# A change to a kernel

A Trainium2 kernel in Tile for eight cores. Each change is traced through the code before it is run; then its result is given, and at the end why.

## The inputs

From the reference program:

~~~python
D_MODEL = 2048
BATCH = 1
SEQ = 256
DEPTH = 1
PLE_DIM = 256
CONV_WIDTH = D_MODEL // 2
CONV_K = 3
HG_DK = 128
HG_DV = 128
HG_HEADS = (D_MODEL // 2) // HG_DV
CHUNK = 32
D_FF = ((8 * D_MODEL // 3 + 127) // 128) * 128
LN_EPS = 1e-5
RMS_EPS = 1e-6
ALPHA = (2.0 * DEPTH) ** 0.25
BETA = (8.0 * DEPTH) ** -0.25
MIX_SIZES = (CONV_WIDTH,) * 3 + (HG_HEADS * HG_DK,) * 2 + (HG_HEADS * HG_DV,) * 2 + (D_MODEL,) * 2
MIX_COLS = sum(MIX_SIZES)
kernel_name = "hybrid_conv_hgrn2_macaron_deepnorm"
_drawn_inputs = setup_float32
def setup_float32(seed: int = 0) -> dict:
    key = jax.random.key(0)
    ks = jax.random.split(key, 18)
    nrm = lambda k, shape, scale: jax.random.normal(k, shape, jnp.float32) * scale
    L = DEPTH
    return {
        "x": nrm(ks[0], (BATCH, SEQ, D_MODEL), 1.0),
        "p": nrm(ks[1], (L, BATCH, SEQ, PLE_DIM), 1.0),
        "ln_g": 1.0 + nrm(ks[2], (L, 4, D_MODEL), 0.02),
        "ln_b": nrm(ks[3], (L, 4, D_MODEL), 0.02),
        "ffn1_w_in": nrm(ks[4], (L, D_MODEL, 2 * D_FF), D_MODEL ** -0.5),
        "ffn1_w_out": nrm(ks[5], (L, D_FF, D_MODEL), BETA * D_FF ** -0.5),
        "mix_w_in": nrm(ks[6], (L, D_MODEL, MIX_COLS), D_MODEL ** -0.5),
        "conv_w": nrm(ks[7], (L, CONV_K, CONV_WIDTH), CONV_K ** -0.5),
        "hg_lower_bound": nrm(ks[8], (L + 1, HG_HEADS * HG_DK), 0.1),
        "hg_norm_w": 1.0 + nrm(ks[9], (L, HG_DV), 0.02),
        "branch_w_conv": nrm(ks[10], (L, CONV_WIDTH, D_MODEL), BETA * CONV_WIDTH ** -0.5),
        "branch_w_hgrn": nrm(ks[11], (L, HG_HEADS * HG_DV, D_MODEL), BETA * (HG_HEADS * HG_DV) ** -0.5),
        "mix_w_out": nrm(ks[12], (L, D_MODEL, D_MODEL), BETA * D_MODEL ** -0.5),
        "ffn2_w_in": nrm(ks[13], (L, D_MODEL, 2 * D_FF), D_MODEL ** -0.5),
        "ffn2_w_out": nrm(ks[14], (L, D_FF, D_MODEL), BETA * D_FF ** -0.5),
        "ple_w_gate": nrm(ks[15], (L, D_MODEL, D_MODEL), D_MODEL ** -0.5),
        "ple_w_proj": nrm(ks[16], (L, PLE_DIM, D_MODEL), BETA * PLE_DIM ** -0.5),
    }
def setup_float32(seed=0):
    import zlib
    import numpy as np
    out = dict(_drawn_inputs(seed))
    spreads = {}
    factors = {'hg_lower_bound': 8.0, 'hg_norm_w': 8.0}
    for name, (base, spread) in spreads.items():
        noise = np.random.default_rng([zlib.crc32(name.encode()), seed]).standard_normal(out[name].shape)
        drawn = base * np.exp(spread * noise) if base else spread * noise
        out[name] = __import__('jax').numpy.asarray(drawn.astype(out[name].dtype))
    for name, factor in factors.items():
        out[name] = (out[name] * factor).astype(out[name].dtype)
    return out
def setup_inputs():
    return {k: jnp.asarray(v).astype(jnp.bfloat16) for k, v in setup_float32(0).items()}
~~~

## The kernel

This version passes the check below.

~~~python
import numpy as np
import ml_dtypes
from concourse import mybir
import concourse.bass as bass
from concourse.kernels.custom_comms import mesh
S8 = ("core_a", "core_b", "hbm")
RG = [list(range(8))]
BF = mybir.dt.bfloat16
I32 = mybir.dt.int32
F32 = mybir.dt.float32
ACT = mybir.ActivationFunctionType
ALU = mybir.AluOpType
AX = mybir.AxisListType.X
ET = mybir.EngineType
ALPHA = 2.0 ** 0.25
LN_EPS = 1e-5
RMS_EPS = 1e-6
FF = 688
KT = [128, 128, 128, 128, 128, 48]
def input_shard_spec():
    return {
        "ffn1_w_out": (None, S8, None),
        "ffn2_w_out": (None, S8, None),
        "conv_w": (None, None, S8),
        "hg_lower_bound": (None, S8),
        "branch_w_conv": (None, None, S8),
        "branch_w_hgrn": (None, None, S8),
        "mix_w_out": (None, S8, None),
        "ple_w_gate": (None, None, S8),
        "ple_w_proj": (None, None, S8),
    }
def _masks():
    s = np.arange(128)[:, None]
    t = np.arange(128)[None, :]
    out = np.zeros((128, 8, 128), np.float32)
    for l in range(7):
        m = 64 >> l
        out[:, l] = (s // (2 * m) == t // (2 * m)) & ((s // m) % 2 == 0) & ((t // m) % 2 == 1)
    out[:, 7] = s == t
    return out
def kernel(tc, ins, outs):
    nc = tc.nc
    PE, V, A, G, SP = nc.tensor, nc.vector, nc.scalar, nc.gpsimd, nc.sync
    pid = nc.sync.partition_id()
    pidv = nc.vector.partition_id()
    sync_dep = mybir.DependencyInfo(mybir.DependencyClass.Sync, mybir.DependencyReason.DATA)
    masks_np = _masks().reshape(128, 1024).astype(ml_dtypes.bfloat16)
    ident_np = np.eye(128, dtype=np.float32).astype(ml_dtypes.bfloat16)
    masks_d = nc.inline_tensor(masks_np, name="gla_masks")
    ident_d = nc.inline_tensor(ident_np, name="ident_tbl")
    with tc.sbuf_pool(name="wts", bufs=1) as wp, tc.sbuf_pool(name="acts", bufs=1) as ap, \
            tc.sbuf_pool(name="work", bufs=2) as wk, tc.sbuf_pool(name="work1", bufs=1) as w1, \
            tc.psum_pool(name="ps", bufs=1) as pp, \
            tc.manual_schedule(engines={ET.PE, ET.DVE, ET.Activation, ET.Pool, ET.SP}):
        def bank(n, dt=F32):
            return pp.tile([128, 512 if dt == F32 else 1024], dt, name=f"bank{n}", tag=f"bank{n}")
        issued = []
        window = [1600000]
        def wload(out, in_, nbytes):
            i = SP.dma_start(out=out, in_=in_)
            acc = 0
            for prev, n in reversed(issued):
                acc += n
                if acc + nbytes > window[0]:
                    tc.add_manual_dep(i.ins, prev.ins.name, sync_dep, reason="load window")
                    break
            issued.append((i, nbytes))
        x_d = ins["x"][0]
        xraw = [ap.tile([128, 2048], BF, name=f"xraw{h}", tag=f"xraw{h}") for h in range(2)]
        for c in range(2):
            wload(xraw[0][:, c * 1024:(c + 1) * 1024], x_d[0:128, c * 1024:(c + 1) * 1024], 128 * 2048)
        ident = ap.tile([128, 128], BF, name="ident")
        A.dma_start(out=ident[:], in_=ident_d[:, :])
        onesr = ap.tile([128, 128], BF, name="onesr")
        V.memset(onesr[:], 1.0 / 128.0)
        wins = [wp.tile([128, 1408], BF, name=f"win{k}") for k in range(16)]
        for t in wins:
            V.memset(t[:, 1392:1408], 0.0)
        wtail = wp.tile([128, 2048], BF, name="wtail")
        V.memset(wtail[:], 0.0)
        hTs = [ap.tile([128, 6, 128], BF, name=f"hT{h}") for h in range(2)]
        for t in hTs:
            V.memset(t[64:128, 5, :], 0.0)
        masks = ap.tile([128, 8, 128], BF, name="masks")
        raws = [ap.tile([64, 128], BF, name=f"raw_{key}") for key in ("ln_g", "ln_b")]
        craw = ap.tile([6, 128], BF, name="craw")
        praw = ap.tile([128, 2, 256], BF, name="praw")
        def load_small():
            for key, raw in zip(("ln_g", "ln_b"), raws):
                wload(raw[:], ins[key][0].rearrange("l (j p) -> (l j) p", p=128), 20000)
            wload(craw[0:3, :], ins["conv_w"][0], 10000)
            wload(craw[3:5, :], ins["hg_lower_bound"][:, :], 10000)
            wload(craw[5:6, :], ins["hg_norm_w"][:, :], 10000)
        def load_small2():
            wload(praw[:], ins["p"][0, 0].rearrange("(h t) c -> t h c", h=2), 128 * 1024)
        def load_ffn(n, otags):
            w_in = ins[f"ffn{n}_w_in"][0]
            w_out = ins[f"ffn{n}_w_out"][0]
            wout = []
            for k in range(16):
                t = wins[k]
                if n == 1 and k == 2:
                    wload(xraw[1][:], x_d[128:256, :], 128 * 4096)
                wload(t[:, 0:704], w_in[k * 128:(k + 1) * 128, bass.ds(pid * FF, 704)], 128 * 1408)
                wload(t[:, 704:1392], w_in[k * 128:(k + 1) * 128, 5504:11008][:, bass.ds(pid * FF, FF)], 128 * 1376)
            for k in range(6):
                t = wtail if k == 5 else wp.tile([128, 2048], BF, name=f"wout{n}_{k}", tag=otags[k])
                if n == 1 and k == 2:
                    load_small()
                for c in range(1 if k == 5 else 2):
                    w = 2048 if k == 5 else 1024
                    wload(t[:KT[k], c * w:(c + 1) * w], w_out[k * 128:k * 128 + KT[k], c * w:(c + 1) * w], KT[k] * w * 2)
                wout.append(t)
            return wins, wout
        def load_mix():
            w = ins["mix_w_in"][0]
            res = {}
            secs = w[:, 0:7168].rearrange("p (s n) -> p s n", s=7)
            for nm, lo, hi in (("hg", 3, 7), ("cv", 0, 3), ("gt", 0, 2)):
                ts = []
                for k in range(16):
                    if k % 4 == 0:
                        c = 128 * (hi - lo) if nm != "gt" else 512
                        t = wp.tile([128, 4, c], BF, name=f"mix_{nm}{k // 4}", tag=f"mix_{nm}{k // 4}")
                    if nm == "gt":
                        if k % 4 == 0:
                            for a in range(2):
                                src = w[k * 128:(k + 4) * 128, 7168 + 2048 * a:9216 + 2048 * a][:, bass.ds(pid * 256, 256)]
                                wload(t[:, :, a * 256:(a + 1) * 256], src.rearrange("(k p) b -> p k b", p=128), 256 * 1024)
                    else:
                        src = secs[k * 128:(k + 1) * 128, lo:hi, bass.ds(pid * 128, 128)]
                        wload(t[:, k % 4, :].rearrange("p (a b) -> p a b", a=hi - lo), src, 128 * c * 4)
                    ts.append(t[:, k % 4, :])
                res[nm] = ts
                if nm == "hg":
                    wload(masks[:].rearrange("p a b -> p (a b)"), masks_d[:, :], 128 * 2048)
            return res
        def load_rows(key, nk, cols, tag):
            per = 2048 // cols
            ts = []
            for i in range((nk + per - 1) // per):
                n = min(per, nk)
                t = wp.tile([128, n, cols], BF, name=f"w_{key}{i}", tag=tag[i])
                if n > 1:
                    for c in range(0, n, n // 2):
                        r0 = (i * per + c) * 128
                        wload(t[:, c:c + n // 2], ins[key][0, r0:r0 + n * 64, :].rearrange("(k p) n -> p k n", p=128), n * 64 * cols * 2)
                else:
                    for c in range(0, cols, cols // 2):
                        wload(t[:, 0, c:c + cols // 2], ins[key][0, i * 128:(i + 1) * 128, c:c + cols // 2], 64 * cols * 2)
                ts += [t[:, k, :] for k in range(n)]
            return ts
        def mm(dst, lhsT, rhs, start, stop):
            PE.matmul(dst, lhsT, rhs, start=start, stop=stop)
        def a2a(h, send, recv):
            mesh.tile_mesh_alltoall_device(tc, recv, send, replica_groups=RG, stream=f"s{h}")
        def allgather(h, dst, mine, pat="R p f -> S p R f"):
            mesh.tile_mesh_allgather_device(tc, dst, mine, pat, replica_groups=RG, stream=f"s{h}")
        def ffn_k(h, banks, k, x, ms=range(11)):
            for m in ms:
                bk = banks[m // 4]
                mm(bk[:, (m % 4) * 128:(m % 4 + 1) * 128], wins[k][:, m * 128:(m + 1) * 128], x(k),
                   k == 0 and m % 4 == 0, k == 15 and m in (3, 7, 10))
        def ffn_end(h, banks, k0, x):
            for ms in (range(0, 4), range(4, 8), range(8, 11)):
                for k in range(k0, 16):
                    ffn_k(h, banks, k, x, ms)
        def ffn_act(h, banks):
            hT = hTs[h]
            sa = w1.tile([128, 6, 128], F32, name="sa", tag="D")
            v3 = lambda t: t.rearrange("p (a b) -> p a b", b=128)
            A.activation(sa[:, 0:4, :].rearrange("p a b -> p (a b)"), banks[0][:], ACT.Silu)
            A.activation(sa[:, 4, :], banks[1][:, 0:128], ACT.Silu)
            A.activation(sa[0:64, 5, :], banks[1][0:64, 128:256], ACT.Silu)
            V.tensor_mul(hT[0:64, 0:3, :], sa[0:64, 0:3, :], v3(banks[1][64:128, 128:512]))
            V.tensor_mul(hT[64:128, 0:2, :], sa[64:128, 0:2, :], v3(banks[1][0:64, 256:512]))
            V.tensor_mul(hT[0:64, 3:6, :], sa[0:64, 3:6, :], v3(banks[2][64:128, 0:384]))
            V.tensor_mul(hT[64:128, 2:5, :], sa[64:128, 2:5, :], v3(banks[2][0:64, 0:384]))
        def down_q(h, q, send, lhs, rhs, nk, engs, bn, scale=None):
            b = bank(bn)
            for k in range(nk):
                for j in range(4):
                    mm(b[:, j * 128:(j + 1) * 128], lhs(k, q * 4 + j), rhs(k), k == 0 and j == 0, k == nk - 1 and j == 3)
            dst = send[:, :, q * 4:(q + 1) * 4, :].rearrange("p s j t -> p j s t")
            src = b[:].rearrange("p (j s t) -> p j s t", j=4, s=8)
            if engs[q] == "v":
                if scale is None:
                    V.tensor_copy(dst, src)
                else:
                    V.tensor_scalar(dst, src, scale, None, op0=ALU.mult)
            else:
                A.activation(dst, src, ACT.Copy, scale=1.0 if scale is None else scale)
        def ffn_down_q(h, q, send, w, engs, bn):
            down_q(h, q, send, lambda k, j: w[1][k][:, j * 128:(j + 1) * 128], lambda k: hTs[h][:, k, :], 6, engs, bn)
        recvs = [ap.tile([128, 8, 256], BF, name=f"recv{h}") for h in range(2)]
        xalls = [ap.tile([128, 8, 256], BF, name=f"xall{h}") for h in range(2)]
        yalls = [ap.tile([128, 8, 256], BF, name=f"yall{h}", tag=f"yall{h}") for h in range(0)]
        def new_send():
            return wk.tile([128, 8, 16, 16], BF, name="send", tag="send")
        def rs(h, send):
            a2a(h, send[:].rearrange("p s j t -> p s (j t)"), recvs[h][:])
        def ln_sum(h, pe=None):
            if pe is not None:
                r0 = bank(pe)[:, 0:256]
                for r in range(8):
                    mm(r0, ident[:], recvs[h][:, r, :], r == 0, r == 7)
                return r0
            rv = recvs[h][:].rearrange("p r f -> p (r f)")
            r2 = w1.tile([128, 1024], BF, name="r2", tag="r2")
            V.tensor_add(r2[:], rv[:, 0:1024], rv[:, 1024:2048])
            r1 = w1.tile([128, 512], BF, name="r1", tag="SM")
            V.tensor_add(r1[:], r2[:, 0:512], r2[:, 512:1024])
            r0 = w1.tile([128, 256], F32, name="r0")
            V.tensor_add(r0[:], r1[:, 0:256], r1[:, 256:512])
            return r0[:]
        def ln_y(r0, scale, axh):
            y = wk.tile([128, 2, 256], F32, name="y")
            V.scalar_tensor_tensor(y[:, 0, :], r0, scale, axh[:].rearrange("p j t -> p (j t)"), op0=ALU.mult, op1=ALU.add)
            return y
        def ln_stats(h, y, act=False):
            st = wk.tile([128, 2, 16], F32, name="st")
            yr = y[:].rearrange("p a (j t) -> p a t j", j=16)
            if act:
                A.activation(y[:, 1, :], y[:, 0, :], ACT.Square)
                V.tensor_reduce(st[:, 0, :], yr[:, 0], op=ALU.add, axis=AX)
                V.tensor_reduce(st[:, 1, :], yr[:, 1], op=ALU.add, axis=AX)
            else:
                V.tensor_mul(y[:, 1, :], y[:, 0, :], y[:, 0, :])
                V.tensor_reduce(st[:], yr, op=ALU.add, axis=AX)
            return st
        def ln_mm(st, bn):
            b = bank(bn)
            PE.matmul(b[:, 0:32], onesd[:], st[:].rearrange("p a t -> p (a t)"), start=True, stop=True)
            return b
        bc = lambda v: v.unsqueeze(1).to_broadcast([128, 16, 16])
        bj = lambda v: v.unsqueeze(2).to_broadcast([128, 16, 16])
        def ln_head(y, b):
            s2 = wk.tile([128, 4, 16], F32, name="s2")
            mean, v_, r_, t_ = (s2[:, i, :] for i in range(4))
            V.tensor_copy(mean, b[:, 0:16])
            V.scalar_tensor_tensor(t_, b[:, 0:16], -1.0, mean, op0=ALU.mult, op1=ALU.mult)
            V.tensor_add(v_, b[:, 16:32], t_)
            A.activation(r_, v_, ACT.Abs_reciprocal_sqrt, bias=epsl[:])
            return mean, r_
        def ln_mid(y, mr, li):
            yn = wk.tile([128, 16, 16], F32, name="yn")
            V.tensor_sub(yn[:], y[:, 0, :].rearrange("p (j t) -> p j t", j=16), bc(mr[0]))
            V.tensor_mul(yn[:], yn[:], bj(lng[:, li, :]))
            return yn
        def ln_tail(yn, mr, li):
            V.tensor_mul(yn[:], yn[:], bc(mr[1]))
            yb = wk.tile([128, 16, 16], BF, name="yb")
            dst = yb[:].rearrange("p t j -> p j t") if li == 2 else yb[:]
            V.tensor_tensor(dst, yn[:], bj(lnb[:, li, :]), op=ALU.add)
            return yb
        def ln_apply(h, y, b, li):
            mr = ln_head(y, b)
            yn = ln_mid(y, mr, li)
            return ln_tail(yn, mr, li), yn
        def ln_resid(h, yn, li):
            a = ap.tile([128, 16, 16], F32, name=f"ax{li}_{h}", tag=f"axn{h}{li % 2}")
            V.scalar_tensor_tensor(a[:], yn[:], ALPHA, bj(lnba[:, li, :]), op0=ALU.mult, op1=ALU.add)
            return a
        def ln_finish(h, y, b, li):
            yb, yn = ln_apply(h, y, b, li)
            allgather(h, xalls[h][:], yb[:].rearrange("p j t -> p (j t)"))
            return ln_resid(h, yn, li) if li < 2 else None
        xf = [lambda j, h=h: xalls[h][:, :, j * 16:(j + 1) * 16] for h in range(2)]
        ffn1 = load_ffn(1, [f"wout{k}" for k in range(5)])
        def warm(n, bn):
            b = bank(bn)
            for _ in range(n):
                PE.matmul(b[:, 0:128], onesr[:], onesr[:], start=True, stop=True)
        warm(28, 5)
        xT = [ap.tile([128, 16, 128], BF, name=f"xT{h}", tag=f"yall{h}") for h in range(2)]
        def x_transpose(h):
            for q in range(2):
                b = bank(6 + q, BF)
                for j in range(8):
                    PE.transpose(b[:, j * 128:(j + 1) * 128], xraw[h][:, (q * 8 + j) * 128:(q * 8 + j + 1) * 128], ident[:])
                dst = xT[h][:, q * 8:(q + 1) * 8, :].rearrange("p a b -> p (a b)")
                (V.tensor_copy if q == 0 else A.copy)(dst, b[:])
        x0 = [lambda j, h=h: xT[h][:, j, :] for h in range(2)]
        x_transpose(0)
        bks = [[bank(3 * h + i) for i in range(3)] for h in range(2)]
        sends = [new_send(), None]
        def down_ko(send, w, k, dbk):
            for j in range(16):
                mm(dbk[j // 4][:, (j % 4) * 128:(j % 4 + 1) * 128], w[1][k][:, j * 128:(j + 1) * 128], hTs[0][:, k, :],
                   k == 0 and j % 4 == 0, k == 5 and j % 4 == 3)
        BK = (2, 3, 5, 7, 9, 12, 14)
        for step in range(16):
            if step < 14:
                ffn_k(0, bks[0], step, x0[0])
            elif step == 14:
                ffn_end(0, bks[0], 14, x0[0])
            if step == 1:
                warm(12, 5)
                x_transpose(1)
            if step in BK:
                ffn_k(1, bks[1], BK.index(step), x0[1])
        ffn_act(0, bks[0])
        ffn_k(1, bks[1], 7, x0[1])
        dbk = [bank(n) for n in (0, 1, 2, 6)]
        for k in range(6):
            down_ko(sends[0], ffn1, k, dbk)
            if k < 3:
                ffn_k(1, bks[1], 8 + k, x0[1])
        for q in range(4):
            dst = sends[0][:, :, q * 4:(q + 1) * 4, :].rearrange("p s j t -> p j s t")
            (V.tensor_copy if q % 2 == 0 else A.copy)(dst, dbk[q][:].rearrange("p (j s t) -> p j s t", j=4, s=8))
        rs(0, sends[0])
        cst = ap.tile([128, 8], F32, name="cst")
        lng = ap.tile([128, 4, 16], F32, name="lng")
        lnb = ap.tile([128, 4, 16], F32, name="lnb")
        lnba = ap.tile([128, 4, 16], F32, name="lnba")
        lbt = ap.tile([128, 6], F32, name="lbt")
        normw = cst[:, 5:6]
        fA, fB, lbn = lbt[:, 2:3], lbt[:, 3:4], lbt[:, 4:5]
        epsr = ap.tile([128, 1], F32, name="epsr")
        V.memset(epsr[:], RMS_EPS)
        epsl = ap.tile([128, 1], F32, name="epsl")
        V.memset(epsl[:], LN_EPS)
        scr = ap.tile([128, 1], F32, name="scr")
        def act_set(fn):
            A.activation(scr[:], epsr[:], fn)
        SILU, RSQ = ACT.Silu, ACT.Abs_reciprocal_sqrt
        onesd = ap.tile([128, 128], F32, name="onesd")
        V.memset(onesd[:], 1.0 / 2048.0)
        axs = [ap.tile([128, 16, 16], F32, name=f"ax0_{h}", tag=f"axn{h}1") for h in range(2)]
        def prep_consts():
            b = bank(7, BF)
            b2 = b[:, 512:1024]
            for i, raw in enumerate(raws):
                PE.transpose(b2[:, i * 64:(i + 1) * 64], raw[:], ident[:64, :64])
            PE.transpose(b2[:, 128:134], craw[:], ident[:6, :6])
            for h in range(2):
                V.tensor_scalar(axs[h][:], xT[h][:, :, bass.ds(pidv * 16, 16)], ALPHA, None, op0=ALU.mult)
            for i, dst in enumerate((lng, lnb)):
                V.tensor_copy(dst[:].rearrange("p a b -> p (a b)"), b2[:, i * 64:(i + 1) * 64])
            V.tensor_copy(cst[:, 0:6], b2[:, 128:134])
            V.tensor_scalar(lnba[:], lnb[:], ALPHA, None, op0=ALU.mult)
            V.tensor_sub(lbt[:, 0:1], cst[:, 3:4], cst[:, 4:5])
            A.activation(lbt[:, 1:2], lbt[:, 0:1], ACT.Tanh, scale=0.5)
            V.tensor_scalar(lbt[:, 2:3], lbt[:, 1:2], 0.25, 0.75, op0=ALU.mult, op1=ALU.add)
            V.tensor_scalar(lbt[:, 3:4], lbt[:, 1:2], -0.25, 0.25, op0=ALU.mult, op1=ALU.add)
            V.tensor_scalar(lbt[:, 4:5], lbt[:, 1:2], 0.25, -0.25, op0=ALU.mult, op1=ALU.add)
        prep_consts()
        ffn_k(1, bks[1], 11, x0[1])
        ffn_end(1, bks[1], 12, x0[1])
        r0 = ln_sum(0, pe=7)
        ffn_act(1, bks[1])
        y0 = ln_y(r0, 0.5, axs[0])
        st0 = ln_stats(0, y0)
        act_set(RSQ)
        sends[1] = new_send()
        ax1 = [None, None]
        for q in range(4):
            ffn_down_q(1, q, sends[1], ffn1, "aaaa", (0, 1, 2, 6)[q])
            if q == 0:
                ax1[0] = ln_finish(0, y0, ln_mm(st0, 3), 0)
                act_set(SILU)
        rs(1, sends[1])
        window[0] = 1050000
        mixw = load_mix()
        window[0] = 900000
        bwc = load_rows("branch_w_conv", 8, 256, ["wout0"])
        bwh = load_rows("branch_w_hgrn", 8, 256, ["wout1"])
        wmo = load_rows("mix_w_out", 2, 2048, ["wout2", "wout3"])
        ffn2 = load_ffn(2, ["mix_hg0", "mix_hg1", "mix_hg2", "mix_hg3", "mix_gt0"])
        load_small2()
        wg = load_rows("ple_w_gate", 16, 256, ["mix_gt2", "mix_gt3"])
        wpj = load_rows("ple_w_proj", 2, 256, ["mix_cv0"])
        class Half:
            pass
        HS = [Half(), Half()]
        def group(nm, h, k0, k1):
            n = 3 if nm == "cv" else 4
            o = HS[h]
            if k0 == 0:
                setattr(o, nm, bank({"hg": (0, 0), "cv": (1, 7), "gt": (6, 6)}[nm][h]))
            bk = getattr(o, nm)
            for k in range(k0, k1):
                for m in range(n):
                    mm(bk[:, m * 128:(m + 1) * 128], mixw[nm][k][:, m * 128:(m + 1) * 128], xf[h](k),
                       k == 0 and m == 0, k == 15 and m == n - 1)
        def gla_act(h):
            o, b0 = HS[h], HS[h].hg
            o.suf = w1.tile([128, 128], F32, name="suf")
            o.pre = w1.tile([128, 128], F32, name="pre")
            V.memset(o.suf[:], 1.0)
            th = w1.tile([128, 128], F32, name="th")
            o.kq = wk.tile([128, 2, 128], BF, name="kq")
            A.activation(th[:], b0[:, 128:256], ACT.Tanh, scale=0.5)
            A.activation(o.pre[:], th[:], ACT.Identity, scale=fB, bias=fA)
            A.activation(o.kq[:, 1, :], b0[:, 0:128], ACT.Silu)
            A.activation(o.kq[:, 0, :], th[:], ACT.Identity, scale=lbn, bias=fB)
            o.vT = w1.tile([128, 128], BF, name="vT")
            A.copy(o.vT[:], b0[:, 256:384])
            o.sg = wk.tile([128, 128], F32, name="sg")
            A.activation(o.sg[:], b0[:, 384:512], ACT.Silu)
        def gla_levels(h, lo, hi):
            o = HS[h]
            if lo == 0:
                o.KD = wk.tile([128, 6, 128], BF, name="KD")
                o.QD = wk.tile([128, 7, 128], BF, name="QD")
                V.tensor_mul(o.QD[:, 0, :], o.pre[:], o.kq[:, 1, :])
            for l in range(lo, hi):
                m = 1 << l
                sv = o.suf[:].rearrange("p (n w) -> p n w", w=2 * m)
                pv = o.pre[:].rearrange("p (n w) -> p n w", w=2 * m)
                bcd = [128, 64 // m, m]
                if l < 6 or h == 0:
                    V.tensor_mul(sv[:, :, 0:m], sv[:, :, 0:m], pv[:, :, 2 * m - 1:2 * m].to_broadcast(bcd))
                if l < 6 or h == 1:
                    V.tensor_mul(pv[:, :, m:2 * m], pv[:, :, m:2 * m], pv[:, :, m - 1:m].to_broadcast(bcd))
                if l < 6:
                    V.tensor_mul(o.KD[:, l, :], o.suf[:], o.kq[:, 0, :])
                    V.tensor_mul(o.QD[:, l + 1, :], o.pre[:], o.kq[:, 1, :])
                else:
                    o.x = ap.tile([128, 128], BF, name=f"kx{h}")
                    V.tensor_mul(o.x[:], (o.suf, o.pre)[h][:], o.kq[:, h, :])
        def gla_v(h):
            o = HS[h]
            tb = bank((7, 0)[h], BF)
            PE.transpose(tb[:, 0:128], o.vT[:], ident[:])
            o.v = ap.tile([128, 128], BF, name=f"v{h}")
            A.copy(o.v[:], tb[:, 0:128])
        def gla_scores(h):
            o = HS[h]
            s0, s1 = bank((3, 5)[h]), bank((4, 0)[h])
            o.SM = w1.tile([128, 8, 128], BF, name="SM", tag="D")
            for l in range(8):
                sb = s0 if l < 4 else s1
                kk = o.kq[:, 0, :] if l in (6, 7) else o.KD[:, 5 - l, :]
                qq = o.kq[:, 1, :] if l == 7 else o.QD[:, 6 - l, :]
                mm(sb[:, (l % 4) * 128:(l % 4 + 1) * 128], kk, qq, True, True)
            if h == 1:
                o.ob = bank(1)
                mm(o.ob[:, 128:256], HS[0].x[:], o.x[:], True, True)
            for c, sb in ((0, s0), (1, s1)):
                sl = slice(c * 4, c * 4 + 4)
                V.tensor_mul(o.SM[:, sl, :].rearrange("p a b -> p (a b)"), sb[:], masks[:, sl, :].rearrange("p a b -> p (a b)"))
            if h == 1:
                o.SX = wk.tile([128, 128], BF, name="SX")
                A.copy(o.SX[:], o.ob[:, 128:256])
        def gla_out(h):
            o = HS[h]
            if h == 0:
                o.ob = bank(5)
            for l in range(8):
                mm(o.ob[:, 0:128], o.v[:], o.SM[:, l, :], l == 0, l == 7 and h == 0)
            if h == 1:
                mm(o.ob[:, 0:128], HS[0].v[:], o.SX[:], False, True)
            o.o2 = wk.tile([128, 128], BF, name="o2")
            A.activation(o.o2[:], o.ob[:, 0:128], ACT.Square)
            o.on = w1.tile([128, 128], F32, name="on")
            V.scalar_tensor_tensor(o.on[:], o.ob[:, 0:128], normw, o.sg[:], op0=ALU.mult, op1=ALU.mult)
        def gla_norm(h):
            o = HS[h]
            mm(o.ob[:, 256:384], onesr[:], o.o2[:], True, True)
            rs_ = w1.tile([128, 128], F32, name="rs")
            A.activation(rs_[:], o.ob[:, 256:384], ACT.Abs_reciprocal_sqrt, bias=epsr[:])
            V.tensor_mul(o.ysend[:, 1, :], o.on[:], rs_[:])
            o.yall = ap.tile([128, 8, 256], BF, name="yall", tag=f"yall{h}")
            allgather(h, o.yall[:], o.ysend[:].rearrange("p a b -> p (a b)"))
        def conv(h):
            o, b1 = HS[h], HS[h].cv
            o.ysend = wk.tile([128, 2, 128], BF, name="ysend")
            cc = w1.tile([128, 384], F32, name="cc", tag="r2")
            A.copy(cc[:], b1[:, 0:384])
            o.u = ap.tile([128, 130], F32, name=f"u{h}")
            if h == 0:
                G.memset(o.u[:, 0:2], 0.0)
            else:
                G.tensor_copy(o.u[:, 0:2], HS[0].u[:, 128:130])
            G.tensor_mul(o.u[:, 2:130], cc[:, 128:256], cc[:, 256:384])
            cvt = w1.tile([128, 3, 128], F32, name="cvt", tag="SM")
            for i in range(3):
                A.activation(cvt[:, i, :], o.u[:, i:i + 128], ACT.Copy, scale=cst[:, i:i + 1])
            G.tensor_add(cvt[:, 0, :], cvt[:, 0, :], cvt[:, 1, :])
            G.tensor_add(cvt[:, 0, :], cvt[:, 0, :], cvt[:, 2, :])
            G.tensor_mul(o.ysend[:, 0, :], cvt[:, 0, :], cc[:, 0:128])
        def gates(h):
            o = HS[h]
            o.tg = wk.tile([128, 4, 128], F32, name="tg")
            A.activation(o.tg[:].rearrange("p a b -> p (a b)"), o.gt[:], ACT.Tanh, scale=0.5)
        def branch(h):
            o = HS[h]
            b = bank(2)
            for g, wt in ((0, bwc), (1, bwh)):
                for jj in range(2):
                    for r in range(8):
                        mm(b[:, (g * 2 + jj) * 128:(g * 2 + jj + 1) * 128], wt[r][:, jj * 128:(jj + 1) * 128],
                           o.yall[:, r, g * 128:(g + 1) * 128], r == 0, r == 7)
            mg2 = w1.tile([128, 512], F32, name="mg2", tag="SM")
            V.scalar_tensor_tensor(mg2[:], o.tg[:].rearrange("p a b -> p (a b)"), 1.0, b[:], op0=ALU.add, op1=ALU.mult)
            o.mg = wk.tile([128, 2, 128], BF, name="mg")
            V.tensor_add(o.mg[:].rearrange("p a b -> p (a b)"), mg2[:, 0:256], mg2[:, 256:512])
        def mixout(h, engs):
            o = HS[h]
            send = new_send()
            for q in range(4):
                down_q(h, q, send, lambda k, j: wmo[k][:, j * 128:(j + 1) * 128], lambda k: o.mg[:, k, :], 2, engs,
                       ((1, 3, 4, 2), (0, 5, 4, 1))[h][q], 0.5)
            rs(h, send)
        group("hg", 0, 0, 16)
        gla_act(0)
        group("cv", 0, 0, 8)
        gla_levels(0, 0, 7)
        r1 = ln_sum(1, pe=2)
        act_set(RSQ)
        group("cv", 0, 8, 16)
        gla_v(0)
        conv(0)
        gla_scores(0)
        y1 = ln_y(r1, 0.5, axs[1])
        warm(12, 7)
        gla_out(0)
        warm(6, 7)
        gla_norm(0)
        st1 = ln_stats(1, y1, act=True)
        group("gt", 0, 0, 8)
        b1 = ln_mm(st1, 7)
        mr1 = ln_head(y1, b1)
        yn1 = ln_mid(y1, mr1, 0)
        yb1 = ln_tail(yn1, mr1, 0)
        allgather(1, xalls[1][:], yb1[:].rearrange("p j t -> p (j t)"))
        ax1[1] = ln_resid(1, yn1, 0)
        act_set(SILU)
        group("gt", 0, 8, 16)
        gates(0)
        branch(0)
        group("hg", 1, 0, 6)
        mixout(0, "vava")
        group("hg", 1, 6, 16)
        gla_act(1)
        act_set(RSQ)
        group("cv", 1, 0, 4)
        y0 = ln_y(ln_sum(0, pe=3), 1.0, ax1[0])
        st0 = ln_stats(0, y0, act=True)
        gla_levels(1, 0, 1)
        group("cv", 1, 4, 12)
        ax2 = [None, None]
        ax2[0] = ln_finish(0, y0, ln_mm(st0, 4), 1)
        group("cv", 1, 12, 16)
        gla_v(1)
        conv(1)
        gla_levels(1, 1, 7)
        group("gt", 1, 0, 16)
        act_set(SILU)
        gates(1)
        act_set(RSQ)
        fb = ((7, 6, 3), (0, 4, 5))
        bks = [[bank(n) for n in fb[0]], None]
        for k in range(2):
            ffn_k(0, bks[0], k, xf[0])
        gla_scores(1)
        for k in range(2, 4):
            ffn_k(0, bks[0], k, xf[0])
        gla_out(1)
        for k in range(4, 6):
            ffn_k(0, bks[0], k, xf[0])
        gla_norm(1)
        for k in range(6, 10):
            ffn_k(0, bks[0], k, xf[0])
        branch(1)
        ffn_k(0, bks[0], 10, xf[0])
        mixout(1, "vava")
        act_set(SILU)
        ffn_end(0, bks[0], 11, xf[0])
        ffn_act(0, bks[0])
        act_set(RSQ)
        y1 = ln_y(ln_sum(1, pe=1), 1.0, ax1[1])
        st1 = ln_stats(1, y1)
        bks[1] = [bank(n) for n in fb[1]]
        sends = [new_send(), None]
        pT = ap.tile([128, 2, 2, 128], BF, name="pT")
        for q in range(4):
            ffn_down_q(0, q, sends[0], ffn2, "aaaa", (2, 7, 6, 1)[q])
            if q == 0:
                ax2[1] = ln_finish(1, y1, ln_mm(st1, 3), 1)
            if q == 2:
                bp = bank(3, BF)
                for hh in range(2):
                    for c in range(2):
                        PE.transpose(bp[:, (hh * 2 + c) * 128:(hh * 2 + c + 1) * 128], praw[:, hh, c * 128:(c + 1) * 128], ident[:])
                V.tensor_copy(pT[:].rearrange("p a b c -> p (a b c)"), bp[:, 0:512])
        rs(0, sends[0])
        ax3 = [None, None]
        pjs = []
        for h in range(2):
            b = bank((7, 2)[h])
            for c in range(2):
                mm(b[:, 0:256], pT[:, h, c, :], wpj[c], c == 0, c == 1)
            pj = wk.tile([128, 256], F32, name="pj")
            V.tensor_scalar(pj[:], b[:, 0:256], 0.5, None, op0=ALU.mult)
            pjs.append(pj)
        for k in range(9):
            ffn_k(1, bks[1], k, xf[1])
        y0 = ln_y(ln_sum(0), 0.5, ax2[0])
        st0 = ln_stats(0, y0)
        ffn_k(1, bks[1], 9, xf[1])
        ax3[0] = ln_finish(0, y0, ln_mm(st0, 3), 2)
        act_set(SILU)
        for k in range(10, 12):
            ffn_k(1, bks[1], k, xf[1])
        ffn_end(1, bks[1], 12, xf[1])
        ffn_act(1, bks[1])
        out = outs[0][0]
        x3 = [xalls[h][:].rearrange("p r f -> p (r f)").rearrange("p (n j) -> p n j", j=16) for h in range(2)]
        fgb = ap.tile([128, 2, 256], BF, name="fgb")
        for i, key in enumerate(("ln_g", "ln_b")):
            wload(fgb[:, i, :], ins[key][0, 3:4, bass.ds(pid * 256, 256)].to_broadcast([128, 256]), 128 * 512)
        def ple(h):
            b = bank((3, 7)[h])
            b2 = bank((5, 2)[h], BF)
            xr = wk.tile([128, 2, 128], BF, name="xr")
            V.tensor_copy(xr[:], x3[h][:, :, bass.ds(pidv * 2, 2)].rearrange("p n j -> p j n"))
            tp = w1.tile([128, 256], F32, name="tp", tag="SM")
            y = wk.tile([128, 2, 256], F32, name="y")
            fs = wk.tile([128, 2, 2], F32, name="fs")
            for c in range(2):
                sl = slice(c * 128, (c + 1) * 128)
                for j in range(16):
                    mm(b[:, sl], x3[h][:, :, j], wg[j][:, sl], j == 0, j == 15)
                    if j == 7:
                        PE.transpose(b2[:, sl], xr[:, c, :], ident[:])
                A.activation(tp[:, sl], b[:, sl], ACT.Tanh, scale=0.5)
                V.scalar_tensor_tensor(tp[:, sl], tp[:, sl], 1.0, pjs[h][:, sl], op0=ALU.add, op1=ALU.mult)
                V.scalar_tensor_tensor(y[:, 0, sl], b2[:, sl], ALPHA, tp[:, sl], op0=ALU.mult, op1=ALU.add, accum_out=fs[:, c, 0:1])
                A.activation(y[:, 1, sl], y[:, 0, sl], ACT.Square, accum_out=fs[:, c, 1:2])
            fr = ap.tile([128, 16, 2], F32, name=f"fr{h}")
            allgather(h, fr[:].rearrange("p (r c) a -> p r (c a)", r=8), fs[:].rearrange("p c a -> p (c a)"))
            return y, fr
        def final(h, y, fr):
            s8 = wk.tile([128, 8], F32, name="s8")
            sm, m, q, v, r = s8[:, 0:2], s8[:, 2:3], s8[:, 3:4], s8[:, 4:5], s8[:, 5:6]
            V.tensor_reduce(sm, fr[:].rearrange("p n a -> p a n"), op=ALU.add, axis=AX)
            V.scalar_tensor_tensor(q, s8[:, 0:1], -1.0, s8[:, 0:1], op0=ALU.mult, op1=ALU.mult)
            V.tensor_scalar(m, s8[:, 0:1], 1.0 / 2048.0, None, op0=ALU.mult)
            V.scalar_tensor_tensor(v, s8[:, 1:2], 2048.0, q, op0=ALU.mult, op1=ALU.add)
            A.activation(r, v, ACT.Abs_reciprocal_sqrt, scale=1.0 / 2048.0 ** 2, bias=epsl[:])
            V.scalar_tensor_tensor(y[:, 1, :], y[:, 0, :], m, fgb[:, 0, :], op0=ALU.subtract, op1=ALU.mult)
            fo = wk.tile([128, 256], BF, name="fo")
            V.scalar_tensor_tensor(fo[:], y[:, 1, :], r, fgb[:, 1, :], op0=ALU.mult, op1=ALU.add)
            fall = ap.tile([128, 2048], BF, name=f"fall{h}", tag=f"xraw{h}")
            allgather(h, fall[:].rearrange("p (r f) -> p r f", r=8), fo[:])
            SP.dma_start(out=out[h * 128:(h + 1) * 128, :], in_=fall[:])
        sends[1] = new_send()
        for q in range(4):
            ffn_down_q(1, q, sends[1], ffn2, "vava", (7, 6, 1, 2)[q])
        rs(1, sends[1])
        f0 = ple(0)
        y1 = ln_y(ln_sum(1, pe=0), 0.5, ax2[1])
        st1 = ln_stats(1, y1, act=True)
        act_set(RSQ)
        warm(16, 6)
        b1 = ln_mm(st1, 4)
        warm(56, 6)
        ax3[1] = ln_finish(1, y1, b1, 2)
        act_set(SILU)
        final(0, *f0)
        f1 = ple(1)
        act_set(RSQ)
        final(1, *f1)
~~~

## The check

Each version is built for the chip and then run in the instruction-level simulator with its race detector on. The run must end, and the outputs must be finite and agree with the reference within bounds. A version can fail by a data race, a semaphore race, a deadlock, NaN or inf, wrong values, a read of memory that it has not written, or a refusal by the build. The simulator fills memory that was never written with NaN and refuses most reads of bytes that still belong to an earlier tile. Tile gives a tile its slot at its first write; tiles of one tag take their slots in the order in which the code first writes them, while other ready work may be reordered; a deadlock over slots is found when the kernel is built. The race detector takes semaphore waits and drains, with what follows from them, as order. Queue order serves between TensorE's matmuls and transposes, except in the row-tile case below; on another engine it does not order a compute instruction's write after an earlier compute instruction's read, whatever the distance. It also counts as data races, when nothing orders them, two engines on one PSUM bank and 32-partition quadrant, reads included; two matmuls from different row tiles of one tiling mode into one bank and quadrant; and two Pool instructions in which different Q7 cores both read or both write the same 16 partitions, the cores being counted from each operand's start partition. A wait on an engine's compute instruction covers its earlier compute instructions. Most reads of SBUF or PSUM bytes last written under another tensor's name are refused, padding included.

## Change 1, to the kernel above

~~~diff
--- before.py
+++ after.py
@@ -596,6 +596,17 @@
             pj = wk.tile([128, 256], F32, name="pj")
             V.tensor_scalar(pj[:], b[:, 0:256], 0.5, None, op0=ALU.mult)
             pjs.append(pj)
+        wgs = []
+        for i in range(2):
+            t = wp.tile([128, 8, 256], BF, name=f"wgs{i}", tag=f"wout{i}")
+            for k in range(8):
+                j = i * 8 + k
+                A.activation(t[:, k, :], wg[j], ACT.Copy, scale=lng[:, 2, j:j + 1])
+                wgs.append(t[:, k, :])
+        lgb = wk.tile([128, 16, 33], BF, name="lgb", tag="QD")
+        V.memset(lgb[:], 0.0)
+        V.tensor_copy(lgb[:, :, 0], lng[:, 2, :])
+        V.tensor_copy(lgb[:, :, 32], lnb[:, 2, :])
         for k in range(9):
             ffn_k(1, bks[1], k, xf[1])
         y0 = ln_y(ln_sum(0), 0.5, ax2[0])
@@ -610,8 +621,12 @@
         out = outs[0][0]
         x3 = [xalls[h][:].rearrange("p r f -> p (r f)").rearrange("p (n j) -> p n j", j=16) for h in range(2)]
         fgb = ap.tile([128, 2, 256], BF, name="fgb")
+        rgb = wk.tile([128, 2, 256], BF, name="rgb", tag="QD")
+        rgs = wk.tile([128, 2, 256], F32, name="rgs", tag="tg")
         for i, key in enumerate(("ln_g", "ln_b")):
             wload(fgb[:, i, :], ins[key][0, 3:4, bass.ds(pid * 256, 256)].to_broadcast([128, 256]), 128 * 512)
+            wload(rgb[:, i, :], ins[key][0, 2:3, bass.ds(pid * 256, 256)].to_broadcast([128, 256]), 128 * 512)
+            V.tensor_scalar(rgs[:, i, :], rgb[:, i, :], ALPHA * (2.0 - i), None, op0=ALU.mult)
         def ple(h):
             b = bank((3, 7)[h])
             b2 = bank((5, 2)[h], BF)
@@ -633,7 +648,43 @@
             fr = ap.tile([128, 16, 2], F32, name=f"fr{h}")
             allgather(h, fr[:].rearrange("p (r c) a -> p r (c a)", r=8), fs[:].rearrange("p c a -> p (c a)"))
             return y, fr
-        def final(h, y, fr):
+        def ple_folded(h):
+            bs = (bank(7), bank(1))
+            b2 = bank(2, BF)
+            xr = wk.tile([128, 2, 128], BF, name="xr")
+            V.tensor_copy(xr[:], x3[h][:, :, bass.ds(pidv * 2, 2)].rearrange("p n j -> p j n"))
+            tp = w1.tile([128, 256], F32, name="tp", tag="SM")
+            y = wk.tile([128, 2, 256], F32, name="y")
+            fs = wk.tile([128, 2, 2], F32, name="fs")
+            u = w1.tile([128, 256], F32, name="u3", tag="r2")
+            col = wk.tile([128, 2], F32, name="col")
+            dg = w1.tile([128, 8, 16], F32, name="dg", tag="D")
+            rw = wk.tile([33, 2, 128], BF, name="rw", tag="kq")
+            srv = sr[:].rearrange("p r (a t) -> p a r t", a=3)
+            A.copy(rw[:].rearrange("p a (r t) -> p a r t", r=8), srv[0:33, 0:3:2])
+            for i, sc in ((0, 1.0), (1, 0.5)):
+                V.scalar_tensor_tensor(dg[:], srv[:, i], sc, ident[:].rearrange("p (r t) -> p r t", r=8),
+                                       op0=ALU.mult, op1=ALU.mult, accum_out=col[:, i:i + 1])
+            for c in range(2):
+                sl = slice(c * 128, (c + 1) * 128)
+                for j in range(16):
+                    mm(bs[c][:, 0:128], x3[h][:, :, j], wgs[j][:, sl], j == 0, False)
+                    if j == 7:
+                        PE.transpose(b2[:, sl], xr[:, c, :], ident[:])
+            V.scalar_tensor_tensor(u[:], b2[:, 0:256], col[:, 0:1], rgs[:, 0, :], op0=ALU.add, op1=ALU.mult)
+            V.scalar_tensor_tensor(u[:], u[:], col[:, 1:2], rgs[:, 1, :], op0=ALU.mult, op1=ALU.add)
+            for c in range(2):
+                sl = slice(c * 128, (c + 1) * 128)
+                mm(bs[c][:, 0:128], rw[0:1, 0, :], crow[0:1, sl], False, False)
+                mm(bs[c][:, 0:128], rw[32:33, 1, :], crow[32:33, sl], False, True)
+                A.activation(tp[:, sl], bs[c][:, 0:128], ACT.Tanh, scale=col[:, 1:2])
+                V.scalar_tensor_tensor(tp[:, sl], tp[:, sl], 1.0, pjs[h][:, sl], op0=ALU.add, op1=ALU.mult)
+                V.scalar_tensor_tensor(y[:, 0, sl], u[:, sl], 1.0, tp[:, sl], op0=ALU.mult, op1=ALU.add, accum_out=fs[:, c, 0:1])
+                A.activation(y[:, 1, sl], y[:, 0, sl], ACT.Square, accum_out=fs[:, c, 1:2])
+            fr = ap.tile([128, 16, 2], F32, name=f"fr{h}")
+            allgather(h, fr[:].rearrange("p (r c) a -> p r (c a)", r=8), fs[:].rearrange("p c a -> p (c a)"))
+            return y, fr
+        def final_stats(fr):
             s8 = wk.tile([128, 8], F32, name="s8")
             sm, m, q, v, r = s8[:, 0:2], s8[:, 2:3], s8[:, 3:4], s8[:, 4:5], s8[:, 5:6]
             V.tensor_reduce(sm, fr[:].rearrange("p n a -> p a n"), op=ALU.add, axis=AX)
@@ -641,6 +692,9 @@
             V.tensor_scalar(m, s8[:, 0:1], 1.0 / 2048.0, None, op0=ALU.mult)
             V.scalar_tensor_tensor(v, s8[:, 1:2], 2048.0, q, op0=ALU.mult, op1=ALU.add)
             A.activation(r, v, ACT.Abs_reciprocal_sqrt, scale=1.0 / 2048.0 ** 2, bias=epsl[:])
+            return m, r
+        def final(h, y, mr):
+            m, r = mr
             V.scalar_tensor_tensor(y[:, 1, :], y[:, 0, :], m, fgb[:, 0, :], op0=ALU.subtract, op1=ALU.mult)
             fo = wk.tile([128, 256], BF, name="fo")
             V.scalar_tensor_tensor(fo[:], y[:, 1, :], r, fgb[:, 1, :], op0=ALU.mult, op1=ALU.add)
@@ -652,15 +706,35 @@
             ffn_down_q(1, q, sends[1], ffn2, "vava", (7, 6, 1, 2)[q])
         rs(1, sends[1])
         f0 = ple(0)
-        y1 = ln_y(ln_sum(1, pe=0), 0.5, ax2[1])
+        r0 = ln_sum(1, pe=0)
+        y16 = wk.tile([128, 16, 16], BF, name="yb")
+        V.scalar_tensor_tensor(y16[:].rearrange("p t j -> p j t"), r0.rearrange("p (j t) -> p j t", j=16), 0.5, ax2[1][:],
+                               op0=ALU.mult, op1=ALU.add)
+        allgather(1, xalls[1][:], y16[:].rearrange("p t j -> p (t j)"))
+        y1 = ln_y(r0, 0.5, ax2[1])
         st1 = ln_stats(1, y1, act=True)
         act_set(RSQ)
-        warm(16, 6)
+        cb = bank(6)
+        for j in range(12):
+            mm(cb[0:33, 0:256], lgb[:, j, :], wg[j], j == 0, False)
         b1 = ln_mm(st1, 4)
-        warm(56, 6)
-        ax3[1] = ln_finish(1, y1, b1, 2)
+        for j in range(12, 16):
+            mm(cb[0:33, 0:256], lgb[:, j, :], wg[j], False, j == 15)
+        crow = wk.tile([33, 256], BF, name="crow", tag="kq")
+        ns = wk.tile([128, 3, 16], F32, name="ns")
+        nt = wk.tile([128, 2, 16], F32, name="nt")
+        V.tensor_scalar(ns[:, 0, :], b1[:, 0:16], -1.0, None, op0=ALU.mult)
+        V.scalar_tensor_tensor(nt[:, 0, :], b1[:, 0:16], 1.0, ns[:, 0, :], op0=ALU.mult, op1=ALU.mult)
+        V.scalar_tensor_tensor(nt[:, 1, :], b1[:, 16:32], LN_EPS, nt[:, 0, :], op0=ALU.add, op1=ALU.add)
+        A.activation(ns[:, 1, :], nt[:, 1, :], ACT.Abs_reciprocal_sqrt)
+        V.scalar_tensor_tensor(ns[:, 2, :], nt[:, 1, :], 0.0, ns[:, 1, :], op0=ALU.max, op1=ALU.mult)
+        sr = wk.tile([128, 8, 48], F32, name="sr", tag="KD")
+        allgather(1, sr[:], ns[:].rearrange("p a t -> p (a t)"))
+        fin0 = final_stats(f0[1])
         act_set(SILU)
-        final(0, *f0)
-        f1 = ple(1)
+        A.copy(crow[:], cb[0:33, 0:256])
+        final(0, f0[0], fin0)
+        warm(12, 4)
+        f1 = ple_folded(1)
         act_set(RSQ)
-        final(1, *f1)
+        final(1, f1[0], final_stats(f1[1]))
~~~

### Trace

1. Hunks, in order.
 a. `wgs`: two tiles [128,8,256] BF on tags `wout0`/`wout1`, sixteen ACT copies of `wg[j]` scaled by `lng[:, 2, j:j+1]`. `lgb` [128,16,33] BF on tag `QD`.
 b. `rgb` (tag `QD`, two SP loads) and `rgs` (tag `tg`, two DVE scalings).
 c. `ple_folded`: banks 7, 1 and 2, tiles `u3` (tag `r2`), `col`, `dg` (tag `D`), `rw` [33,2,128] (tag `kq`), and reads of `sr` and `crow`.
 d. `final` is split into `final_stats` and `final`.
 e. Tail: `y16` (tag `yb`) is gathered before normalisation. `cb` is on bank 6, `crow` on `kq`, `ns`/`nt` are new, `sr` is on `KD`, and `warm(16, 6)`/`warm(56, 6)` are replaced by `warm(12, 4)`.

2. Slots of `wgs`. `wout0`/`wout1` last held `bwc`/`bwh`, 8·256·2 = 4096 bytes, the same size as the new tiles. Their last readers are the matmuls of `branch(1)`, issued well before. `ffn2` uses tags `mix_hg0..3`, `mix_gt0` and `wtail`, so nothing later claims these two. `wg` has 16 entries (per = 8, two tiles), and j = 0, 7, 15 map to `wgs[0]`, `wgs[7]` and tile 1 row 7. The loads of `wg` are issued earlier on SP, and their slots `mix_gt2`/`mix_gt3` are freed by `group("gt", 1, 0, 16)`, also earlier. No cycle follows.

3. Tags of two buffers.
 - `QD` is 1792 bytes: h0, h1, then `lgb` (1056) over h0 and `rgb` (1024) over h1. Both old readers end in `gla_scores`.
 - `tg`: `rgs` (2048) takes the slot of h0, last read in `branch(0)`.
 - `KD`: `sr` is 8·48·4 = 1536 bytes, exactly the old size, over h0.
 - `kq`: `crow` is first written before `rw`, so they take the slots of h0 and h1, and both stay live.
 The growth is `ns`, `nt` and `col`, under 1 KiB in all.

4. Are all bytes written before they are read? `lgb` gets a memset of the whole tile, then columns 0 and 32. `cb[0:33, 0:256]` is fully covered by an output of M = 33, and `crow` copies all 33 rows. `rw` receives planes 0 and 2 for all 33 partitions. `rgb[:, i, :]` is loaded just before its scaling. No unwritten read appears here.

5. Is the algebra right? `ns` holds −mean, r and sigma: `nt[:, 0]` = −mean², `nt[:, 1]` = E2 + eps − mean², and plane 2 is that value times its reciprocal root. The gate should be r·(y·gW − mean·(gW) + sigma·(bW)). `cb` row 0 is gW and row 32 is bW, and `rw` planes carry −mean and sigma. The tanh scale `col[:, 1:2]` is 0.5·r, taken from the diagonal by `ident` with n = 16r + t. The residual is (y − mean)·2αg·0.5r + αb, which is α(g·r·(y − mean) + b). `y16` is laid out t, j, so `x3`'s (n j) view matches. The values agree.

6. PSUM banks.
 - Bank 6 was last the second quarter of `ffn_down_q(1, ...)`; `cb` follows its evacuation.
 - `ln_mm` on bank 4 runs between j = 11 and j = 12, and its start flag affects bank 4 only. The Trainium skill's PSUM page limits the clear to the written bank and quadrants, so the sum in bank 6 survives.
 - `warm(12, 4)` makes a new tile of tag `bank4`, which waits for the DVE reads of `b1`.
 - `ple_folded` holds 7, 1 and 2, while `ple(0)` held 3 and 5.
 Engine against engine, the banks are ordered by the tile releases.

7. Operand legality. The DVE instructions with PSUM take one PSUM tensor each (`b1` with `ns`, `b2` with `rgs`, `r0` with `ax2[1]`). Pointer scalars are [128,1] fp32. The matmul operands are BF16, and partition 32 is an allowed start for a row tile. No refusal shows in the printed lines.

8. TensorE against TensorE in `ple_folded`. For c = 0 the sixteen matmuls with K = 128 go to bank 7, j = 0 with start. After both c loops come
 `mm(bs[c][:, 0:128], rw[0:1, 0, :], crow[0:1, sl], False, False)`
 `mm(bs[c][:, 0:128], rw[32:33, 1, :], crow[32:33, sl], False, True)`.
 Does queue order serve here? The first has K = 1 at start partition 0, the second K = 1 at start partition 32. The Trainium skill's TensorE page takes the row position from where the operands start in SBUF, and slices at 32i land in distinct row groups that run concurrently. So these are row tiles (0, 0) and (32, 0) of the 32-row mode.

9. Do they share a bank and quadrant? Both outputs are `bs[0][:, 0:128]`: bank 7, partitions 0-127, columns 0-127, all four quadrants. The skill's PSUM page says two TensorE writes from different row tiles of one tiling mode into one bank × quadrant collide, and that software must synchronise them. Between the two lines there is no instruction and no wait. Tile gives two TensorE instructions queue order only, which is not enough across row tiles. For c = 1 the same pair falls on bank 1. The tanh ACT read waits only after the second matmul, so it does not separate the pair.

10. Could the pair be exempt? A full 128-row mode is impossible for the second, since its operands start at partition 32. The first has one row at partition 0, the same K, so the same mode. The output shape is the same too. The suspicion stands.

11. Remaining places. The gathers of `y16` and `sr` follow each other on stream `s1`, with the data of the second (`ns`) not depending on receipt of the first. The mesh library's semaphores are not in the printed lines, so nothing is concluded. `final_stats` keeps `s8` alive through `m, r`, and its two slots serve two calls.

12. Weighing. Slots, values and written bytes hold up. The one fault met is the pair of rank-one matmuls from row tiles 0 and 32 into one bank, unordered on every schedule because the two lines are adjacent on the queue. The forecast is that the race detector reports a PSUM bank conflict between these matmuls in `ple_folded(1)`.

Verdict before the run: it fails with a data race (chance of passing: 10 in 100).

### Result

The version failed with a data race.

~~~text
concourse.bass_interp.WorkerRaceCondition: Worker process crashed during simulation: 1 (exit code 1), 2 (exit code 1), 3 (exit code 1), 4 (exit code 1), 5 (exit code 1), 6 (exit code 1)
Worker 1 raised bass_rust.PsumBankConflict: PSUM bank conflict (core 0): PE WRITE(bank7_2778) and the earlier PE WRITE(bank7_2778) both use PSUM bank 2, partitions 0-31, and nothing orders them: the earlier instruction is PE instruction #3694 and engine PE is only synchronized with PE instructions through #3600. PSUM collision: two Tensor Engine matmuls from different row tiles (stationary operands at SBUF partitions 0 and 32, tiling mode 32x128) write the same PSUM bank quadrant (partitions 0-127 and 0-127) without ordering. The PE array runs different row tiles of one tiling mode concurrentl [cut]
Prior Instruction I-2829 :  PE Matmult out=[dt.float32@bank7_2778_set:[[512, 128], [1, 128]]] in=[dt.bfloat16@crow_2731_set:[[256, 1], [1, 128]], dt.bfloat16@rw_2789_set:[[256, 1], [1, 128]]] start_tensor_calc=False stop_tensor_calc=False tile_size=(32, 128) tile_position=(0, 0) ldweights=False  layer=timed_kernel
Current Instruction I-2830 :  PE Matmult out=[dt.float32@bank7_2778_set:[[512, 128], [1, 128]]] in=[dt.bfloat16@crow_2731_set+8192:[[256, 1], [1, 128]], dt.bfloat16@rw_2789_set+8320:[[256, 1], [1, 128]]] start_tensor_calc=False stop_tensor_calc=True tile_size=(32, 128) tile_position=(32, 0) ldweights=False  update:S[PE_88]+=10 layer=timed_kernel
Prior Instruction Traceback:
File "kernel.py", line 738, in kernel
f1 = ple_folded(1)
File "kernel.py", line 678, in ple_folded
mm(bs[c][:, 0:128], rw[0:1, 0, :], crow[0:1, sl], False, False)
File "kernel.py", line 154, in mm
PE.matmul(dst, lhsT, rhs, start=start, stop=stop)
Current Instruction
~~~

## Trying a fix

Steps 8 and 9 found this fault. I-2829 and I-2830 are its pair, `rw[0:1]` and `rw[32:33]` against `crow`, tile positions (0, 0) and (32, 0), mode 32x128, both into `bank7_2778`. Rows 1-31 of `crow` are zero, so one matmul over 33 rows gives both products, for bank 1 too.

~~~diff
--- before.py
+++ after.py
@@ -660,7 +660,8 @@
             col = wk.tile([128, 2], F32, name="col")
             dg = w1.tile([128, 8, 16], F32, name="dg", tag="D")
-            rw = wk.tile([33, 2, 128], BF, name="rw", tag="kq")
+            rw = wk.tile([33, 128], BF, name="rw", tag="kq")
             srv = sr[:].rearrange("p r (a t) -> p a r t", a=3)
-            A.copy(rw[:].rearrange("p a (r t) -> p a r t", r=8), srv[0:33, 0:3:2])
+            A.copy(rw[0:32, :].rearrange("p (r t) -> p r t", r=8), srv[0:32, 0])
+            A.copy(rw[32:33, :].rearrange("p (r t) -> p r t", r=8), srv[32:33, 2])
             for i, sc in ((0, 1.0), (1, 0.5)):
                 V.scalar_tensor_tensor(dg[:], srv[:, i], sc, ident[:].rearrange("p (r t) -> p r t", r=8),
@@ -676,6 +677,5 @@
             for c in range(2):
                 sl = slice(c * 128, (c + 1) * 128)
-                mm(bs[c][:, 0:128], rw[0:1, 0, :], crow[0:1, sl], False, False)
-                mm(bs[c][:, 0:128], rw[32:33, 1, :], crow[32:33, sl], False, True)
+                mm(bs[c][:, 0:128], rw[:], crow[:, sl], False, True)
                 A.activation(tp[:, sl], bs[c][:, 0:128], ACT.Tanh, scale=col[:, 1:2])
                 V.scalar_tensor_tensor(tp[:, sl], tp[:, sl], 1.0, pjs[h][:, sl], op0=ALU.add, op1=ALU.mult)
~~~

One matmul with K = 33 from partition 0 ends each sum, so no second row tile writes banks 7 or 1. `lgb` is zero outside columns 0 and 32, so rows 1-31 of `crow` add nothing against the finite `-mean` rows of `rw`. The two copies write disjoint partitions, and the `kq` slot does not grow. What remains open is the pair of close gathers on `s1`, whose semaphores this race may have hidden, and the bounds of the folded gate. Chance of passing: 77 in 100.

The patched version passed the check.

The run confirms that one matmul over 33 rows, from partition 0, ends each sum without the conflict and within the bounds; the patched version was not run on a chip. The patch cures the fault: the second row tile is gone. It gives up one ACT copy for two and the second plane of `rw`, and it now rests on the memset of `lgb`, which keeps rows 1-31 of `crow` at zero. The folded gate stays whole.

## Why change 1 failed

The deciding rule, in the message and in the Trainium skill's PSUM page, is that matmuls from different row tiles of one tiling mode may not write one bank and quadrant unordered, and queue order does not supply that order. Before the change no matmul had operands starting above partition 0, so queue order was enough.

A chip would be harmed too: the PSUM page measures error 1004 at four or more fp32 columns per matmul, and these write 128.

The trace in hindsight. Steps 8 and 9 decided it, and step 10 rightly ruled out an exemption by mode; all three hold. Step 11's question about stream `s1` rested on lines left out. The patched version leaves both gathers as they were and passed, which settles it for the simulator only.

To carry over. When a change adds matmuls that contract over fewer than 128 rows, whether they accumulate or not, check the start partitions of their operands against those of the other matmuls that write the same PSUM bank: different row tiles of one mode in one bank and quadrant need more than queue order.
